# A change to a kernel

A Trainium2 kernel in Tile for eight cores. Each change is traced through the code before it is run; then its result is given, and at the end why.

## The inputs

From the reference program:

~~~python
D_MODEL = 1024
BATCH = 1
SEQ = 512
DEPTH = 2
GRID_W = 64
CTX_LEN = 256
D_MIX = D_MODEL
N_GROUPS_MIX = 4
GROUP_W = D_MIX // N_GROUPS_MIX
D_FF = 4 * D_MODEL
NORM_EPS = 1e-6
GN_EPS = 1e-5
CONV_K = 31
CONV_NORM_GROUPS = 4
RW_HEAD = 64
RW_HEADS = GROUP_W // RW_HEAD
RW_DECAY_LORA = 64
RW_A_LORA = 64
RW_GATE_LORA = 128
RW_LNX_EPS = 64e-5
POOL_WINDOWS = (2, 4, 8, 16)
POOL_CH = GROUP_W // len(POOL_WINDOWS)
MLA_HEADS = 4
MLA_NOPE = 64
MLA_ROPE = 32
MLA_V = 64
MLA_Q_RANK = 256
MLA_KV_RANK = 128
ROPE_BASE = 10000.0
Q_BLOCK = 128
N_CONV_IN = 2 * GROUP_W
N_POOL_IN = GROUP_W
N_Q_IN = MLA_Q_RANK
N_RW_IN = 3 * GROUP_W + RW_GATE_LORA + 2 * RW_DECAY_LORA + 2 * RW_A_LORA
N_KV_IN = MLA_KV_RANK + MLA_ROPE
OFF_POOL = N_CONV_IN
OFF_Q = OFF_POOL + N_POOL_IN
OFF_RW = OFF_Q + N_Q_IN
OFF_KV = OFF_RW + N_RW_IN
P_IN = OFF_KV + N_KV_IN
RW_R = 0
RW_K = GROUP_W
RW_V = 2 * GROUP_W
RW_G = 3 * GROUP_W
RW_W = RW_G + RW_GATE_LORA
RW_A = RW_W + 2 * RW_DECAY_LORA
~~~

The reference program's inputs, by name, type and shape, before any split over the cores:

~~~text
x: bfloat16 [1, 512, 1024]
c: bfloat16 [1, 1024]
ctx: bfloat16 [1, 256, 1024]
c_ctx: bfloat16 [1024]
ada_w: bfloat16 [2, 1024, 6144]
ada_b: bfloat16 [2, 6144]
norm1_g: bfloat16 [2, 1024]
norm2_g: bfloat16 [2, 1024]
w_in: bfloat16 [2, 1024, 2336]
w_out: bfloat16 [2, 1024, 1024]
conv_dw: bfloat16 [2, 31, 256]
conv_db: bfloat16 [2, 256]
conv_gn_g: bfloat16 [2, 256]
conv_gn_b: bfloat16 [2, 256]
conv_pw: bfloat16 [2, 256, 256]
pool_w: bfloat16 [2, 4, 64, 64]
pool_scale: bfloat16 [2, 256]
rw_mu_prev: bfloat16 [2, 1152]
rw_mu_next: bfloat16 [2, 1152]
rw_w0: bfloat16 [2, 2, 256]
rw_w2: bfloat16 [2, 2, 64, 256]
rw_a0: bfloat16 [2, 2, 256]
rw_a2: bfloat16 [2, 2, 64, 256]
rw_g2: bfloat16 [2, 128, 256]
rw_kk: bfloat16 [2, 256]
rw_ka: bfloat16 [2, 256]
rw_rk: bfloat16 [2, 4, 64]
rw_lnx_g: bfloat16 [2, 256]
rw_lnx_b: bfloat16 [2, 256]
mla_qn_g: bfloat16 [2, 256]
mla_wuq: bfloat16 [2, 256, 384]
mla_kvn_g: bfloat16 [2, 128]
mla_wukv: bfloat16 [2, 128, 512]
mlp_w1: bfloat16 [2, 1024, 4096]
mlp_w2: bfloat16 [2, 4096, 1024]
final_g: bfloat16 [1024]
~~~

## The kernel

This version passes the check below. Parts that the changes do not touch are left out, as marked.

~~~python
import contextlib
import numpy as np
import ml_dtypes
import concourse.bass as bass
from concourse import mybir
F = mybir.ActivationFunctionType
A = mybir.AluOpType
AX = mybir.AxisListType
BF = mybir.dt.bfloat16
F32 = mybir.dt.float32
G8 = [list(range(8))]
ALL8 = ("core_a", "core_b", "hbm")
HD = ("core_a", "core_b")
CDEC = 0.5 * float(np.exp(-0.5))
def input_shard_spec():
    return {
        "x": (None, ALL8, None),
        "ctx": (None, ALL8, None),
        "ada_w": (None, None, ALL8),
        "ada_b": (None, ALL8),
        "mlp_w1": (None, None, ALL8),
        "mlp_w2": (None, ALL8, None),
# ... lines 23 to 54 left out
        inv = np.zeros((128, 2, 96))
# ... lines 56 to 62 left out
        hp = (c // 2) % 2
        cf[c, 64 * hp:64 * hp + 64, 258] = 1.0
    return cb.astype(ml_dtypes.bfloat16), cf
def bc(ap, axis, n):
    a = ap.unsqueeze(axis)
    shp = list(a.shape)
    shp[axis] = n
    return a.broadcast_to(shp)
def kernel(tc, ins, outs):
    nc = tc.nc
    V, S, P, T, DQ = nc.vector, nc.scalar, nc.gpsimd, nc.tensor, nc.sync
# ... lines 74 to 79 left out
    QS = [slice(0, 64), slice(64, 128)]
    MAN = {mybir.EngineType.PE, mybir.EngineType.DVE, mybir.EngineType.Activation, mybir.EngineType.Pool}
    MAN2 = {mybir.EngineType.PE, mybir.EngineType.DVE, mybir.EngineType.Activation}
    SYNC = mybir.DependencyInfo(mybir.DependencyClass.Sync, mybir.DependencyReason.DATA)
    hd64 = (pid // 2) * 64
    d64 = (pid % 2) * 64
    with tc.sbuf_pool(name="sb", bufs=1) as sb, tc.psum_pool(name="pA", bufs=4) as pA, \
            tc.psum_pool(name="pB", bufs=2) as pB, tc.psum_pool(name="pC", bufs=2) as pC:
        def st(name, shape, dt=BF, tag=None):
            return sb.tile(list(shape), dt, name=name, tag=tag or name)
        def pa(dt=F32):
            return pA.tile([128, 512 if dt == F32 else 1024], dt, tag="a", name="psa")
        def pb(dt=F32):
            return pB.tile([128, 512 if dt == F32 else 1024], dt, tag="b", name="psb")
        def pc(dt=F32):
            return pC.tile([128, 512 if dt == F32 else 1024], dt, tag="c", name="psc")
        def mm(out, lhsT, rhs, start=True, stop=True):
            return T.matmul(out, lhsT, rhs, start=start, stop=stop, skip_group_check=True)
        def tr(out, in_, ident):
            return T.transpose(out, in_, ident)
        def act(out, in_, f, **k):
            return S.activation(out, in_, f, **k)
        def tt(out, a, b, op, eng=None):
            return (eng or V).tensor_tensor(out=out, in0=a, in1=b, op=op)
        def ts(out, a, s1, s2, op0, op1=A.bypass, eng=None):
            return (eng or V).tensor_scalar(out, a, s1, s2, op0, op1)
        def stt(out, a, s, b, op0, op1):
            return V.scalar_tensor_tensor(out=out, in0=a, scalar=s, in1=b, op0=op0, op1=op1)
        def exchange(pairs):
            with tc.collective(replica_groups=G8, shared_outs=[o for o, _, _ in pairs], sems=1) as cc:
                (recv,) = cc.sems
                inc = 0
                for o, i, k in pairs:
                    inc += cc.remote_dma_broadcast_einops(o, i, remote_sem=recv, **k)
                cc.wait_inc(recv, inc, acquire=[o for o, _, _ in pairs])
        cin = st("cin", [16, 128])
        DQ.dma_start(out=cin[0:8, :], in_=ins["c"][0].rearrange("(k p) -> k p", p=128))
        S.dma_start(out=cin[8:16, :], in_=ins["c_ctx"][:].rearrange("(k p) -> k p", p=128))
        ident = st("ident", [128, 128])
        S.dma_start(out=ident[:], in_=id_d[:, :])
        r128 = lambda ap: ap.rearrange("l (k p) -> k l p", p=128)
        RA = st("prowA", [32, 2, 128])
# ... lines 122 to 125 left out
        S.dma_start(out=RA[16:22], in_=r128(ins["ada_b"]))
        S.dma_start(out=RA[0:8], in_=r128(ins["norm1_g"]))
        S.dma_start(out=RA[8:16], in_=r128(ins["norm2_g"]))
# ... lines 129 to 137 left out
        TRI = cb[:, 0:128]
# ... lines 139 to 142 left out
        I2 = cb[:, 448:512]
# ... lines 144 to 187 left out
        SEG = ((0, 0, 64), (1, 64, 96))
        def load_params():
            R = st("prow", [85, 2, 128])
# ... lines 191 to 201 left out
            SW = {}
# ... lines 203 to 228 left out
        def load_poolw():
            for g in range(4):
                o = 64 * (g % 2)
                DQ.dma_start(out=SW["poolw"][o:o + 64, :, g // 2, o:o + 64], in_=ins["pool_w"][:, g].rearrange("l p c -> p l c"))
        def conv_diags(l, eng):
            cvd = st("cvd", [128, 62, 64])
            for j in range(0, 62, 16):
                n = min(16, 62 - j)
                tt(cvd[:, j:j + n, :], bc(I2, 1, n), bc(pars[:, l, j:j + n], 2, 64), A.mult, eng=eng)
            return cvd
        def load_in(l, dep=None):
            W = {}
            wi = ins["w_in"][l].rearrange("(k p) c -> p k c", p=128)
            W["rwg"] = st("w_rwg", [128, 8, 1152])
            for k in range(0, 8, 2):
                later(dep, W["rwg"][:, k:k + 2, :], wi[:, k:k + 2, 1024:2176])
            W["qkv"] = st("w_qkv", [128, 8, 416])
            later(dep, W["qkv"][:, :, 0:256], wi[:, :, 768:1024])
            later(dep, W["qkv"][:, :, 256:416], wi[:, :, 2176:2336])
            for nm in ("w2d", "a2d", "w0", "poolw"):
                W[nm] = SW[nm][:, l]
            return W
        def load_cp(l, W):
            wi = ins["w_in"][l].rearrange("(k p) c -> p k c", p=128)
            W["cp"] = st("w_cp", [128, 8, 768], tag="big2")
            for k in range(0, 8, 4):
                DQ.dma_start(out=W["cp"][:, k:k + 4, :], in_=wi[:, k:k + 4, 0:768])
        def later(dep, out, in_):
            d = DQ.dma_start(out=out, in_=in_)
            if dep is not None:
                tc.add_manual_dep(d.ins, dep.ins.name, SYNC, reason="weights behind the exchange")
        def load_mix(l, W, dep):
            W["wukv"] = st("wukv", [128, 512])
            later(dep, W["wukv"][:], ins["mla_wukv"][l])
            W["wuq"] = st("wuq", [128, 2, 384])
            later(dep, W["wuq"][:], ins["mla_wuq"][l].rearrange("(k p) c -> p k c", p=128))
            W["g2"] = st("g2", [128, 256])
            later(dep, W["g2"][:], ins["rw_g2"][l])
            W["pw"] = st("pw", [128, 2, 256])
            later(dep, W["pw"][:], ins["conv_pw"][l].rearrange("(k p) c -> p k c", p=128))
        def load_out(l, W, dep):
            W["out"] = st("w_out", [128, 8, 1024])
            wo = ins["w_out"][l].rearrange("(k p) c -> p k c", p=128)
            for k in range(0, 8, 2):
                later(dep, W["out"][:, k:k + 2, :], wo[:, k:k + 2, :])
        def load_mlp(l, W, dep):
            W["w1"] = st("w1", [128, 8, 512])
            w1 = ins["mlp_w1"][l].rearrange("(k p) c -> p k c", p=128)
            W["w2"] = st("w2", [128, 4, 1024])
            w2 = ins["mlp_w2"][l].rearrange("(k p) c -> p k c", p=128)
            for k in range(2):
                later(dep, W["w1"][:, 4 * k:4 * k + 4, :], w1[:, 4 * k:4 * k + 4, :])
            for k in range(2):
                later(dep, W["w2"][:, 2 * k:2 * k + 2, :], w2[:, 2 * k:2 * k + 2, :])
        def ada(l):
# ... lines 284 to 301 left out
            return m6, gm
        def rms_rep(n, pool=pa):
            sq = st("sq", [128, 8, 96])
            act(sq[:, :, 0:n], x[:, :, 0:n], F.Square)
# ... lines 306 to 317 left out
        def norm_mod(dst, pieces, gmi, m6, jb, n, done, lo=None):
# ... lines 319 to 323 left out
            R = rms_rep(n)
# ... lines 325 to 337 left out
            return last
        def resid(po, m0, nm, a0, pc, m6, jg):
            tmp = st("rtmp", [128, 8, 64], F32, tag="hid")
            for s, a, b in pc:
                t = tmp[:, 0:nm, 0:b - a]
                xs = x[:, m0:m0 + nm, a:b]
                tt(t, po[:, :, a - a0:b - a0], bc(m6[:, jg, m0:m0 + nm, s], 2, b - a), A.mult)
                last = tt(xs, xs, t, A.add)
            return last
        def layer(l, W, m6, gm, hooks):
            NT = 96 if l == 0 else 64
            HT = NT // 2
# ... lines 350 to 352 left out
            NB = 3 if l == 0 else 2
# ... lines 354 to 360 left out
            def fm(ps, j, w):
                for k in range(8):
                    wk = w(k)
                    if len(wk.shape) == 2:
                        mm(ps[:, 96 * j:96 * j + 96], wk, h[:, k, :], start=(k == 0), stop=(k == 7))
                    else:
                        for a in range(2):
                            mm(ps[64 * a:64 * a + 64, 96 * j:96 * j + 96], wk[:, a], h[:, k, :], start=(k == 0), stop=(k == 7))
# ... lines 369 to 397 left out
            with (tc.issue_after(hooks["prev"].ins) if hooks["prev"] else contextlib.nullcontext()):
                dgs = []
                for g in range(3):
                    M = 128
# ... lines 402 to 421 left out
            def rope(dst, src, nh, n, tmpname, eng=V):
                t1 = st(tmpname + "a", [96, nh, 32], F32)
                t2 = st(tmpname + "b", [96, nh, 32], F32)
                tt(t1[0:n], src, bc(cosT[0:n], 1, nh), A.mult, eng=eng)
                for a in range(2):
                    for j in range(2):
                        o, q_ = 16 * a + 8 * j, 16 * a + 8 * (1 - j)
                        tt(t2[0:n, :, o:o + 8], src[:, :, q_:q_ + 8], bc(sinT[0:n, o:o + 8], 1, nh), A.mult, eng=eng)
                tt(dst, t1[0:n], t2[0:n], A.add, eng=eng)
            def stack(dst, src, lo_at, eng=V):
                hi = [j for j in range(3) if j != lo_at]
                for j in hi:
                    eng.tensor_copy(dst[:, :, j, :], src)
                tt(dst[:, :, lo_at, :], src, dst[:, :, hi[0], :], A.subtract, eng=eng)
            kv = {}
            def kv_thread():
# ... lines 438 to 448 left out
                QN = st("QN", [128, 3, 2, 96])
# ... lines 450 to 470 left out
            def own_thread():
                tcg = st("tcg", [128, 192], F32)
                act(tcg[:], p3_[:, 192:384], F.Tanh, scale=0.5)
                stt(own[:, 0:2, :].rearrange("p a t -> p (a t)"), tcg[:], 1.0, p3_[:, 0:192], A.add, A.mult)
                yield
                p4_ = pc()
                for a in range(2):
                    fm(p4_, a, lambda k: W["cp"][:, k, 512 + 128 * a:640 + 128 * a])
                fm(p4_, 2, lambda k: wr[:, k, 768:896])
                S.copy(own[:, 2:5, :].rearrange("p a t -> p (a t)"), p4_[:, 0:288])
                exchange([(Eall[:, 1:9], own[:], dict(repeat="R p f t -> S p R f t"))])
            def groupnorm(src_ps, eps, nm):
                s6 = st(nm + "s6", [96, 4, 6], F32)
                mv = st(nm + "mv", [96, 4, 2], F32)
                for g in range(4):
                    V.bn_stats(s6[0:NT, g, :], src_ps[:, 64 * g:64 * g + 64])
                    V.bn_aggr(mv[0:NT, g, :], s6[0:NT, g, :])
                ve = st(nm + "ve", [96, 4], F32)
                ts(ve[0:NT], mv[0:NT, :, 1], eps, None, A.add)
                rs = st(nm + "rs", [96, 4], F32)
                tt(rs[0:NT], ve[0:NT], mhalf[0:NT, 0:4], A.pow, eng=P)
                xh = st(nm + "xh", [96, 256])
                for g in range(4):
                    ts(xh[0:NT, 64 * g:64 * g + 64], src_ps[:, 64 * g:64 * g + 64], mv[0:NT, g, 0:1], rs[0:NT, g:g + 1], A.subtract, A.mult)
                return xh
# ... lines 496 to 500 left out
            def pool_thread():
                def nslot(s, a):
                    return Eall[:, bass.ds(pid + s, 1), :, a:a + 15].rearrange("p o f t -> p (o f) t")
# ... lines 504 to 529 left out
                    tt(win[:, a, 0:NB], win[:, a, 0:NB], iv, A.mult, eng=P)
                    tt(dl[:, a, 0:NB], win[:, a, 0:NB], up[:, a, 0:NB, 15:47], A.subtract, eng=P)
                yield
                pp = pc()
                for a in range(2):
                    mm(pp[:, 96 * a:96 * a + NT], W["poolw"][:, a, :], dl[:, a, 0:NB].rearrange("p b t -> p (b t)"))
                for a in range(2):
                    act(ypl[:, a, 0:NT], pp[:, 96 * a:96 * a + NT], F.Copy, scale=par[:, 68 + a:69 + a])
                yd["ypl"] = ypl
                yield
# ... lines 540 to 549 left out
                sgt = st("sgt", [128, 96])
                ts(sgt[:, 0:NT], tg[:, 0:NT], 0.5, 0.5, A.mult, A.add)
                yield
                pgt = pc()
                for a in range(2):
                    mm(pgt[:, 96 * a:96 * a + NT], W["g2"][:, 128 * a:128 * a + 128], sgt[:, 0:NT])
                gate = st("gate", [128, 2, 96])
                S.copy(gate[:, :, 0:NT], pgt[:, 0:192].rearrange("p (h t) -> p h t", t=96)[:, :, 0:NT])
                yd["gate"] = gate
            def conv_thread():
                cv = st("cv", [128, 2, 96])
                pcv = pc()
                for a in range(2):
                    for j in range(31):
                        for q in QS:
                            mm(pcv[q, 96 * a:96 * a + NT], hooks["cvd"][q, 2 * j + a, :], uc[q, a, 0:NB, j:j + 32], start=(j == 0), stop=(j == 30))
                        if j % 6 == 5:
                            yield
                    act(cv[:, a, 0:NT], pcv[:, 96 * a:96 * a + NT], F.Identity, scale=0.5, bias=par[:, 62 + a:63 + a])
                yield
                pt = pc(BF)
                for a in range(2):
                    tr(pt[0:NT, 128 * a:128 * a + 128], cv[:, a, 0:NT], ident[:])
                yield
                xh = groupnorm(pt[0:NT, 0:256], 1e-5, "cg_")
                yield
                pt2 = pc(BF)
                for a in range(2):
                    tr(pt2[:, 96 * a:96 * a + NT], xh[0:NT, 128 * a:128 * a + 128], ident[0:NT, 0:NT])
                gh = st("gh", [128, 4], F32)
                ts(gh[:], par[:, 64:68], 0.5, None, A.mult)
                yield
                zc = st("zc", [128, 2, 96], F32)
# ... lines 583 to 589 left out
                yield
                ycv = st("ycv", [128, 2, 96])
                for m in range(2):
                    pcv = pc()
                    for a in range(2):
                        mm(pcv[:, 0:NT], W["pw"][:, a, 128 * m:128 * m + 128], scv[:, a, 0:NT], start=(a == 0), stop=(a == 1))
                    S.copy(ycv[:, m, 0:NT], pcv[:, 0:NT])
                yd["ycv"] = ycv
            def att_thread():
                QN, ckv, ckt, krT = kv["t"]
# ... lines 600 to 608 left out
                def hilo(dst, ps, direct=False):
                    if direct:
                        S.copy(dst[0], ps)
                        tt(dst[1], ps, dst[0], A.subtract)
                        return
                    f = st("hlf", [128, 2, 96], F32, tag="tcg")
                    S.copy(f[:, :, 0:NT], ps)
                    S.copy(dst[0], f[:, :, 0:NT])
                    tt(dst[1], f[:, :, 0:NT], dst[0], A.subtract, eng=P)
# ... lines 618 to 655 left out
                for hh in range(4):
                    tr(pt[0:96, 96 * hh:96 * hh + NT], qst[0:NT, hh].rearrange("p a c -> p (a c)"), ident[0:NT, 0:NT])
                qrT = st("qrT", [96, 4, 96])
                V.tensor_copy(qrT[:, :, 0:NT], pt[0:96, 0:384].rearrange("p (h t) -> p h t", t=96)[:, :, 0:NT])
                PT = st("PT", [96, 8, 384], tag="hid")
                NP = 384 if l == 0 else 256
                def score(dst, n_, hh, t0, t1, r0, r1, k0, k1):
                    a, b = ((qab[:, 0, hh, t0:t1], ckv[:, r0:r1, 0, k0:k1]), (qab[:, 1, hh, t0:t1], ckv[:, r0:r1, 0, k0:k1]),
                            (qab[:, 0, hh, t0:t1], ckv[:, r0:r1, 1, k0:k1]), (qrT[:, hh, t0:t1], krT[:, r0:r1, k0:k1]))[n_]
                    return mm(dst, a, b, start=(n_ == 0), stop=(n_ == 3))
                def softmax(parts, name, pr):
                    mx = st("mx" + name, [128, 3], F32)
                    sm = st("sm" + name, [128, 3], F32)
                    for i, (ps, d) in enumerate(parts):
                        V.tensor_reduce(mx[:, i:i + 1], ps, AX.X, A.max)
                        yield
                    if len(parts) == 2:
                        tt(mx[:, 0:1], mx[:, 0:1], mx[:, 1:2], A.max)
                    ts(mx[:, 2:3], mx[:, 0:1], -sc, None, A.mult)
                    for i, (ps, d) in enumerate(parts):
                        act(d, ps.rearrange("p (r t) -> p r t", r=d.shape[1]), F.Exp, scale=sc, bias=mx[:, 2:3], accum_out=sm[:, i:i + 1])
                        yield
                    if len(parts) == 2:
                        tt(sm[:, 0:1], sm[:, 0:1], sm[:, 1:2], A.add)
                    V.reciprocal(sm[:, 2:3], sm[:, 0:1])
                    return sm[:, 2:3]
                def flip(pr, o):
                    pt = pb(BF)
                    for r in range(8):
                        tr(pt[0:96, 128 * r:128 * r + 128], pr[:, r, :], ident[:])
                    V.tensor_copy(PT[:, :, o:o + 128], pt[0:96, :].rearrange("p (r t) -> p r t", r=8))
                yield
                inv = {}
                for hp in range(2):
                    s1, s2 = pb(), pb()
                    for s_, r_ in ((s1, 0), (s2, 4)):
                        for n_ in range(4):
                            for e in range(2):
                                score(s_[64 * e:64 * e + 64, 0:384], n_, 2 * hp + e, 0, 64, r_, r_ + 4, 0, 96)
                            if n_ % 2:
                                yield
                    pr = sb.tile([128, 8, 96], BF, name="pr", tag="pr", bufs=2)
                    inv[hp] = yield from softmax([(s1[:, 0:384], pr[:, 0:4, :]), (s2[:, 0:384], pr[:, 4:8, :])], f"l{hp}", pr)
                    yield
                    flip(pr, 128 * hp)
                    yield
                if l == 0:
                    s1 = pb()
                    for hh in range(4):
                        pass
                    for n_ in range(4):
                        for hh in range(4):
                            score(s1[32 * hh:32 * hh + 32, 0:256], n_, hh, 64, 96, 0, 8, 64, 96)
                    yield
                    prc = sb.tile([128, 8, 96], BF, name="pr", tag="pr", bufs=2)
                    P.memset(prc[:], 0.0)
                    inv[2] = yield from softmax([(s1[:, 0:256], prc[:, :, 64:96])], "c", prc)
                    yield
                    flip(prc, 256)
                yield
                pol = pb()
                for r in range(8):
                    mm(pol[:, 0:NP], ckt[:, r, :], PT[:, r, 0:NP], start=(r == 0), stop=(r == 7))
                ol = st("ol", [128, 384])
                S.copy(ol[:, 0:NP], pol[:, 0:NP])
                yield
                yat = st("yat", [128, 2, 96])
                po = pb()
                for hp in range(2):
                    for e in range(2):
                        hh = 2 * hp + e
                        mm(po[64 * e:64 * e + 64, 64 * hp:64 * hp + 64], ol[:, 64 * hh:64 * hh + 64], wkv4[:, hh, 1, :])
                yield
                yt = st("yt", [128, 3, 64])
                for hp in range(2):
                    act(yt[:, hp, :], po[:, 64 * hp:64 * hp + 64], F.Copy, scale=inv[hp])
                if l == 0:
                    poc = pb()
                    for hh in range(4):
                        mm(poc[32 * hh:32 * hh + 32, 0:64], ol[:, 256 + 32 * hh:288 + 32 * hh], wkv4[:, hh, 1, :])
                    act(yt[:, 2, :], poc[:, 0:64], F.Copy, scale=inv[2])
                for hp in range(2):
                    pt = pb(BF)
                    for e in range(2):
                        q = slice(64 * e, 64 * e + 64)
                        tr(pt[q, 0:64], yt[q, hp, :], ident[q, q])
                    S.copy(yat[:, hp, 0:64], pt[:, 0:64])
                if l == 0:
                    pt = pb(BF)
                    tr(pt[0:64, 0:128], yt[:, 2, :], ident[:])
                    for hh in range(4):
                        S.copy(yat[64 * (hh % 2):64 * (hh % 2) + 64, hh // 2, 64:96], pt[0:64, 32 * hh:32 * hh + 32])
                yd["yat"] = yat
            def runs(r, g, o, n):
                if o + 128 * n <= 771:
                    return pb3[r, g, o:o + 128 * n].rearrange("q (i u) -> q i u", u=128)[:, :, 0:64]
                return pb3[r, g, o - 64:o - 64 + 128 * n].rearrange("q (i u) -> q i u", u=128)[:, :, 64:128]
            def shift2(g):
                z = [pa(), pa()]
                for i0, n, o in ((0, 2, 0), (2, 4, 257)):
                    for t in range(3):
                        for p in range(2):
                            for r in range(2):
                                mm(z[r][QS[p], 64 * i0:64 * i0 + 64 * n], dgs[g][QS[r], t, :], runs(QS[r], g, o + 64 * p + t, n), start=(t == 0), stop=(t == 2))
                return z
            lo = slice(64, 128)
            DM, DC = 0, 0
            wsrc = hooks["wsrc"]
            SVf = st("SVf", [128, 12, 64])
            SVb = st("SVb", [128, 12, 64])
            BV = st("BV", [128, 12, 64])
# ... lines 767 to 819 left out
            EC = st("EC", [64, 6, 2], F32)
            ECf = st("ECf", [64, 12], F32)
            ECb = st("ECb", [64, 12], F32)
            YB = st("YB", [64, 2, 12, 64])
            threads = dict(kv=kv_thread(), own=own_thread(), pool=pool_thread(), conv=conv_thread(), att=att_thread(), val=value_thread())
            def fill(nm, n=1):
                for _ in range(n):
                    if next(threads[nm], 0) == 0:
                        return
            def drain():
                for _ in range(64):
                    fill("att")
                    fill("conv")
                    fill("pool")
            fill("kv", 2)
            fill("own")
            zw, za = shift2(0)
            fill("kv")
            th = st("th", [128, 384])
            act(th[:], zw[:, 0:384], F.Tanh)
# ... lines 840 to 883 left out
            tt(dD[:], bc(I2, 1, 6), bc(D2[:], 2, 64), A.mult)
            fill("kv", 2)
            pD = pa()
            for q in QS:
                mm(pD[q, 0:384], ones64[q, :], dD[q].rearrange("p i t -> p (i t)"))
            fill("own")
            av = st("av", [128, 384], tag="sgw")
            ts(av[:], tha[:], 0.5, 0.5, A.mult, A.add)
            uv = st("uv", [128, 384], tag="th")
# ... lines 893 to 900 left out
            AR = st("AR", [128, 6, 2, 64])
            BK = st("BK", [128, 6, 2, 64])
            At = AR[:, :, 0, :]
            Rt = AR[:, :, 1, :]
            rkd = st("rkd", [128, 384])
            tt(rkd[:], zrs[:], kd[:], A.mult, eng=P)
            def warm(ps, n):
                for _ in range(n):
                    mm(ps[:, 0:512], ident[:], wsrc[:, 0:512])
            def mmp(d, lhsT, rhs, i0=0, n=6):
                ps = pa()
                w = rhs(0, QS[0]).shape[-1]
                warm(ps, d)
                for i in range(i0, i0 + n):
                    for q in QS:
                        first = mm(ps[q, w * (i - i0):w * (i - i0) + w], lhsT(i, q), rhs(i, q))
                if d < 0:
                    hooks["gathered"](first)
                return ps[:, 0:w * n].rearrange("p (i t) -> p i t", t=w)
            sel = lambda t: (lambda i, q: t[q, i, :])
            flat2 = lambda t: (lambda i, q: t[q, i].rearrange("p a t -> p (a t)"))
            Q = st("Q0", [128, 6, 64])
            U = st("U0", [128, 6, 64])
            Uo = st("Uo", [128, 6, 64])
            AA = st("AA", [128, 6, 128])
            Z = st("Z0", [128, 6, 128])
# ... lines 927 to 937 left out
            for hh in range(2):
# ... lines 939 to 942 left out
                S.copy(zraw[:, sl, :], pus[hh])
            tt(M1[:], Q[:], bc(I2, 1, 6), A.add)
            tt(Uo[:], zraw[:, :, 0:64], bc(mUo, 1, 6), A.mult, eng=P)
            tt(Z[:, :, 0:64], zraw[:, :, 64:128], bc(mINC, 1, 6), A.mult, eng=P)
            tt(AA[:, :, 64:128], AA[:, :, 64:128], bc(mQA[:, 64:128], 1, 6), A.mult, eng=P)
            def ev(name, ps, eng, add=None):
                t = st(name, [128, 6, 64], tag=dict(N1="U0", NT1="Q0", N2="U2", NT2="Q2", NT4="U4", M2="tha", M3="kkr").get(name, name))
                if add is not None:
                    tt(t[:], ps, add[:], A.add)
                elif eng is S:
                    S.copy(t[:], ps)
                else:
                    V.tensor_copy(t[:], ps)
                return t
            def zstep(lhsT, Zi, name, neg=False):
                Zn = st(name, [128, 6, 128], tag=dict(Z2="Z0").get(name, name))
                for hh in range(2):
                    sl = slice(3 * hh, 3 * hh + 3)
                    pz = mmp(DM if hh == 0 else 0, sel(lhsT), sel(Zi), 3 * hh, 3)
                    if neg:
                        stt(Zn[:, sl, :], Zi[:, sl, :], -1.0, pz, A.mult, A.subtract)
                    else:
                        tt(Zn[:, sl, :], pz, Zi[:, sl, :], A.add)
                return Zn
# ... lines 967 to 984 left out
            N, NT_ = ev("N1", pn, S), ev("NT1", pnt, V)
# ... lines 986 to 993 left out
            Z2 = zstep(NT_, Z1, "Z2")
            fill("val")
            fill("att")
            NT4 = ev("NT4", mmp(DM, sel(N2), sel(NT2)), S)
            fill("val")
            fill("pool")
            Z3 = zstep(NT2, Z2, "Z1")
            fill("val")
            Z = zstep(NT4, Z3, "Z2", neg=True)
            fill("val")
            fill("val")
            Wt = st("Wt", [128, 12, 128])
            Wv = Wt[:].rearrange("q (g i p) t -> q g i p t", p=2, g=2)
            pwg = []
            for g in range(2):
                pws = [pc(), pc()] if g else [pa(), pa()]
                for ii in range(3):
                    for p in range(2):
                        mm(pws[p][:, 128 * ii:128 * ii + 128], ident[:], base[:, 6 * g + 2 * ii + p, :], start=(ii == 0), stop=False)
                pwg.append(pws)
            for g in range(2):
                pws = pwg[g]
# ... lines 1016 to 1023 left out
            ob = [3, 2, 1, 0] + list(range(11, 3, -1))
            pys = [pa(), pa()]
            begun = set()
            FILL = [("val", "conv"), ("val", "att"), ("val", "att"), ("att", "conv"), ("att", "conv"), ("att", "conv"), ("att", "pool"), ("att", "conv"), ("att", "pool"), ("att", "conv"), ("att", "pool")]
            def y_part(c, lhsT, rhs):
                b = c // 6
                mm(pys[b][0:64, 64 * (c % 6):64 * (c % 6) + 64], lhsT, rhs, start=(b not in begun), stop=True)
                begun.add(b)
            for n in range(12):
                cf_, cb_ = of[n], ob[n]
                if n < 11:
# ... lines 1035 to 1038 left out
                    mm(pbk[0:64, 0:64], Wt[:, cb_, 64:128], SVb[:, cb_, :])
                    act(SVb[0:64, ob[n + 1], :], pbk[0:64, 0:64], F.Copy, scale=ECb[:, cb_:cb_ + 1])
                y_part(cf_, SVf[:, cf_, :], Wt[:, cf_, 0:64])
                y_part(cb_, SVb[0:64, cb_, :], Wt[0:64, cb_, 0:64])
                if n < 11:
                    fill(FILL[n][0])
                    fill(FILL[n][1])
            S.copy(YB[:, 0, 0:6, :].rearrange("p c t -> p (c t)"), pys[0][0:64, 0:384])
            V.tensor_copy(YB[:, 0, 6:12, :].rearrange("p c t -> p (c t)"), pys[1][0:64, 0:384])
            YR = st("YR", [64, 8, 2, 96])
            prs = [(YR[:, :, a, 0:64], YB[:, a, 4:12, :], dict(rearrange="R v S t -> S v R t")) for a in range(2)]
            if l == 0:
                prs += [(YR[:, :, a, 64:96], YB[:, a, 0:4, :].rearrange("v c (u t) -> v (c u) t", t=32),
                         dict(rearrange="R v S t -> S v R t")) for a in range(2)]
            ms_.__exit__(None, None, None)
            ms_ = tc.manual_schedule(engines=MAN2)
            ms_.__enter__()
            exchange(prs)
            drain()
            ycv, ypl, yat = yd["ycv"], yd["ypl"], yd["yat"]
            nm = 512 // NT if l else 4
            pos = []
            def out_part(po, m0, parts, first):
                for m in range(m0, m0 + nm):
                    for k, src in parts:
                        mm(po[:, NT * (m - m0):NT * (m - m0) + NT], W["out"][:, k, 128 * m:128 * m + 128], src[:, k % 2, 0:NT],
                           start=(first and m == m0 and k == 0), stop=(k == 3))
            for m0 in range(0, 8, nm):
                pos.append(pb())
                out_part(pos[-1], m0, ((0, ycv), (1, ycv), (4, ypl), (5, ypl), (6, yat), (7, yat)), True)
            ms_.__exit__(None, None, None)
            yrp = pa()
            for hh in range(4):
                for d in range(2):
                    mm(yrp[0:NT, 64 * hh:64 * hh + 64], YR[:, 2 * hh + d, 0, 0:NT], I2[0:64, :], start=(d == 0), stop=(d == 1))
            xhr = groupnorm(yrp[0:NT, 0:256], 64e-5, "rg_")
            pbs = pa()
            for hh in range(4):
                for d in range(2):
                    mm(pbs[64 * (hh % 2):64 * (hh % 2) + 64, 96 * (hh // 2):96 * (hh // 2) + NT], I2[0:64, :], YR[:, 2 * hh + d, 1, 0:NT], start=(d == 0), stop=(d == 1))
            pt = pa(BF)
            for a in range(2):
                tr(pt[:, 96 * a:96 * a + NT], xhr[0:NT, 128 * a:128 * a + 128], ident[0:NT, 0:NT])
            yrw = st("yrw", [128, 2, 96])
            yrt = st("yrt", [128, 2, 96], F32)
            for a in range(2):
                act(yrt[:, a, 0:NT], pt[:, 96 * a:96 * a + NT], F.Identity, scale=par[:, 73 + a:74 + a], bias=par[:, 75 + a:76 + a])
                tt(yrt[:, a, 0:NT], yrt[:, a, 0:NT], pbs[:, 96 * a:96 * a + NT], A.add)
            tt(yrw[:, :, 0:NT], yrt[:, :, 0:NT], yd["gate"][:, :, 0:NT], A.mult)
            hooks["mixed"]()
            for i, po in enumerate(pos):
                out_part(po, nm * i, ((2, yrw), (3, yrw)), False)
                resid(po[:, 0:nm * NT].rearrange("p (m t) -> p m t", t=NT), nm * i, nm, 0, [sg for sg in SEG if sg[1] < NT], m6, 2)
            PCS = [[(0, 0, 48)], [(0, 48, 64), (1, 64, 96)]] if l == 0 else [[(0, 0, 32)], [(0, 32, 64)]]
            h2 = [st(f"h2_{c}", [128, 8, HT], tag=("kkn", "zks")[c]) for c in range(2)]
            NP8 = 64 * HT
            blk = [hflat[:, NP8 * c:NP8 * c + NP8].rearrange("p (r k t) -> p r k t", r=8, k=8) for c in range(2)]
            def send(c):
                exchange([(blk[c], h2[c][:], dict(repeat="R p k t -> S p R k t"))])
            n2last = norm_mod(lambda a, b: h2[a // HT][:, :, a % HT:a % HT + b - a], PCS, gm[:, 1], m6, 3, NT, send)
            hooks["normed2"](n2last)
            NC = 8 * HT
            hid = st("hid", [128, 4, 2, 8, HT])
            for c in range(2):
                for m in range(4):
# ... lines 1104 to 1108 left out
                    rl = sb.tile([128, 384], BF, name="rl", tag="rl", bufs=3)
# ... lines 1110 to 1136 left out
        def normed0(inst):
            with tc.issue_after(inst.ins):
                hk0["cvd"] = conv_diags(0, V)
        def gathered0(inst):
            load_out(0, W0, inst)
            aw1["t"] = st("ada_w", [128, 8, 768], tag="big2")
            src = ins["ada_w"][1].rearrange("(k p) c -> p k c", p=128)
            for m in range(3):
                later(inst, aw1["t"][:, :, 256 * m:256 * m + 256], src[:, :, 256 * m:256 * m + 256])
            load_mlp(0, W0, inst)
            nx["W"] = load_in(1, inst)
        def mixed0():
            nx["mod"] = ada(1)
        def gathered2_0(inst):
            load_mix(1, nx["W"], inst)
            load_out(1, nx["W"], inst)
        def normed2_0(inst):
            with tc.issue_after(inst.ins):
                hk1["cvd"] = conv_diags(1, V)
# ... lines 1156 to 1162 left out
        R = rms_rep(64)
# ... lines 1164 to 1168 left out
        pt = pa(BF)
# ... lines 1170 to 1177 left out
~~~

## The check

Each version is built for the chip and then run in the instruction-level simulator with its race detector on. The run must end, and the outputs must be finite and agree with the reference within bounds. A version can fail by a data race, a semaphore race, a deadlock, NaN or inf, wrong values, a read of memory that it has not written, or a refusal by the build. The simulator fills memory that was never written with NaN and refuses most reads of bytes that still belong to an earlier tile. Tile gives a tile its slot at its first write; tiles of one tag take their slots in the order in which the code first writes them, while other ready work may be reordered; a deadlock over slots is found when the kernel is built. The race detector takes semaphore waits and drains, with what follows from them, as order. Queue order serves between TensorE's matmuls and transposes, except in the row-tile case below; on another engine it does not order a compute instruction's write after an earlier compute instruction's read, whatever the distance. It also counts as data races, when nothing orders them, two engines on one PSUM bank and 32-partition quadrant, reads included; two matmuls from different row tiles of one tiling mode into one bank and quadrant; and two Pool instructions in which different Q7 cores both read or both write the same 16 partitions, the cores being counted from each operand's start partition. A wait on an engine's compute instruction covers its earlier compute instructions. Most reads of SBUF or PSUM bytes last written under another tensor's name are refused, padding included.

## Change 1, to the kernel above

~~~diff
--- before.py
+++ after.py
@@ -530,7 +530,7 @@
                     tt(win[:, a, 0:NB], win[:, a, 0:NB], iv, A.mult, eng=P)
                     tt(dl[:, a, 0:NB], win[:, a, 0:NB], up[:, a, 0:NB, 15:47], A.subtract, eng=P)
                 yield
-                pp = pc()
+                pp = pa()
                 for a in range(2):
                     mm(pp[:, 96 * a:96 * a + NT], W["poolw"][:, a, :], dl[:, a, 0:NB].rearrange("p b t -> p (b t)"))
                 for a in range(2):
@@ -550,7 +550,7 @@
                 sgt = st("sgt", [128, 96])
                 ts(sgt[:, 0:NT], tg[:, 0:NT], 0.5, 0.5, A.mult, A.add)
                 yield
-                pgt = pc()
+                pgt = pa()
                 for a in range(2):
                     mm(pgt[:, 96 * a:96 * a + NT], W["g2"][:, 128 * a:128 * a + 128], sgt[:, 0:NT])
                 gate = st("gate", [128, 2, 96])
@@ -567,13 +567,13 @@
                             yield
                     act(cv[:, a, 0:NT], pcv[:, 96 * a:96 * a + NT], F.Identity, scale=0.5, bias=par[:, 62 + a:63 + a])
                 yield
-                pt = pc(BF)
+                pt = pa(BF)
                 for a in range(2):
                     tr(pt[0:NT, 128 * a:128 * a + 128], cv[:, a, 0:NT], ident[:])
                 yield
                 xh = groupnorm(pt[0:NT, 0:256], 1e-5, "cg_")
                 yield
-                pt2 = pc(BF)
+                pt2 = pa(BF)
                 for a in range(2):
                     tr(pt2[:, 96 * a:96 * a + NT], xh[0:NT, 128 * a:128 * a + 128], ident[0:NT, 0:NT])
                 gh = st("gh", [128, 4], F32)
@@ -590,7 +590,7 @@
                 yield
                 ycv = st("ycv", [128, 2, 96])
                 for m in range(2):
-                    pcv = pc()
+                    pcv = pa()
                     for a in range(2):
                         mm(pcv[:, 0:NT], W["pw"][:, a, 128 * m:128 * m + 128], scv[:, a, 0:NT], start=(a == 0), stop=(a == 1))
                     S.copy(ycv[:, m, 0:NT], pcv[:, 0:NT])
@@ -658,7 +658,6 @@
                 qrT = st("qrT", [96, 4, 96])
                 V.tensor_copy(qrT[:, :, 0:NT], pt[0:96, 0:384].rearrange("p (h t) -> p h t", t=96)[:, :, 0:NT])
                 PT = st("PT", [96, 8, 384], tag="hid")
-                NP = 384 if l == 0 else 256
                 def score(dst, n_, hh, t0, t1, r0, r1, k0, k1):
                     a, b = ((qab[:, 0, hh, t0:t1], ckv[:, r0:r1, 0, k0:k1]), (qab[:, 1, hh, t0:t1], ckv[:, r0:r1, 0, k0:k1]),
                             (qab[:, 0, hh, t0:t1], ckv[:, r0:r1, 1, k0:k1]), (qrT[:, hh, t0:t1], krT[:, r0:r1, k0:k1]))[n_]
@@ -679,15 +678,29 @@
                         tt(sm[:, 0:1], sm[:, 0:1], sm[:, 1:2], A.add)
                     V.reciprocal(sm[:, 2:3], sm[:, 0:1])
                     return sm[:, 2:3]
-                def flip(pr, o):
-                    pt = pb(BF)
+                def flip(pr, o, pool):
+                    pt = pool(BF)
                     for r in range(8):
                         tr(pt[0:96, 128 * r:128 * r + 128], pr[:, r, :], ident[:])
                     V.tensor_copy(PT[:, :, o:o + 128], pt[0:96, :].rearrange("p (r t) -> p r t", r=8))
-                yield
-                inv = {}
-                for hp in range(2):
-                    s1, s2 = pb(), pb()
+                yat = st("yat", [128, 2, 96])
+                ol = st("ol", [128, 384])
+                yt = st("yt", [128, 3, 64])
+                yd["yat"] = yat
+                def out_rows(pool, c, n, inv, put):
+                    pol = pool()
+                    for r in range(8):
+                        mm(pol[:, 0:128], ckt[:, r, :], PT[:, r, 128 * c:128 * c + 128], start=(r == 0), stop=(r == 7))
+                    S.copy(ol[:, 128 * c:128 * c + 128], pol[:, 0:128])
+                    yield
+                    po = pool()
+                    for i in range(128 // n):
+                        mm(po[n * i:n * i + n, 0:64], ol[:, 128 * c + n * i:128 * c + n * i + n], wkv4[:, i if n == 32 else 2 * c + i, 1, :])
+                    act(yt[:, c, :], po[:, 0:64], F.Copy, scale=inv)
+                    yield
+                    put(pool(BF))
+                def pair(hp, sp, pool):
+                    s1, s2 = sp(), sp()
                     for s_, r_ in ((s1, 0), (s2, 4)):
                         for n_ in range(4):
                             for e in range(2):
@@ -695,57 +708,35 @@
                             if n_ % 2:
                                 yield
                     pr = sb.tile([128, 8, 96], BF, name="pr", tag="pr", bufs=2)
-                    inv[hp] = yield from softmax([(s1[:, 0:384], pr[:, 0:4, :]), (s2[:, 0:384], pr[:, 4:8, :])], f"l{hp}", pr)
+                    inv = yield from softmax([(s1[:, 0:384], pr[:, 0:4, :]), (s2[:, 0:384], pr[:, 4:8, :])], f"l{hp}", pr)
+                    flip(pr, 128 * hp, pool)
                     yield
-                    flip(pr, 128 * hp)
-                    yield
-                if l == 0:
-                    s1 = pb()
-                    for hh in range(4):
-                        pass
+                    def put(pt):
+                        for e in range(2):
+                            q = slice(64 * e, 64 * e + 64)
+                            tr(pt[q, 0:64], yt[q, hp, :], ident[q, q])
+                        S.copy(yat[:, hp, 0:64], pt[:, 0:64])
+                    yield from out_rows(pool, hp, 64, inv, put)
+                def context(pool):
+                    s1 = pool()
                     for n_ in range(4):
                         for hh in range(4):
                             score(s1[32 * hh:32 * hh + 32, 0:256], n_, hh, 64, 96, 0, 8, 64, 96)
                     yield
                     prc = sb.tile([128, 8, 96], BF, name="pr", tag="pr", bufs=2)
                     P.memset(prc[:], 0.0)
-                    inv[2] = yield from softmax([(s1[:, 0:256], prc[:, :, 64:96])], "c", prc)
+                    inv = yield from softmax([(s1[:, 0:256], prc[:, :, 64:96])], "c", prc)
+                    flip(prc, 256, pool)
                     yield
-                    flip(prc, 256)
-                yield
-                pol = pb()
-                for r in range(8):
-                    mm(pol[:, 0:NP], ckt[:, r, :], PT[:, r, 0:NP], start=(r == 0), stop=(r == 7))
-                ol = st("ol", [128, 384])
-                S.copy(ol[:, 0:NP], pol[:, 0:NP])
-                yield
-                yat = st("yat", [128, 2, 96])
-                po = pb()
-                for hp in range(2):
-                    for e in range(2):
-                        hh = 2 * hp + e
-                        mm(po[64 * e:64 * e + 64, 64 * hp:64 * hp + 64], ol[:, 64 * hh:64 * hh + 64], wkv4[:, hh, 1, :])
-                yield
-                yt = st("yt", [128, 3, 64])
-                for hp in range(2):
-                    act(yt[:, hp, :], po[:, 64 * hp:64 * hp + 64], F.Copy, scale=inv[hp])
+                    def put(pt):
+                        tr(pt[0:64, 0:128], yt[:, 2, :], ident[:])
+                        for e in range(2):
+                            S.copy(yat[64 * e:64 * e + 64, :, 64:96], pt[0:64, 0:128].rearrange("p (h e t) -> p h e t", e=2, t=32)[:, :, e, :])
+                    yield from out_rows(pool, 2, 32, inv, put)
+                threads["h0"] = pair(0, pb, pb)
+                threads["h1"] = pair(1, pc, pc)
                 if l == 0:
-                    poc = pb()
-                    for hh in range(4):
-                        mm(poc[32 * hh:32 * hh + 32, 0:64], ol[:, 256 + 32 * hh:288 + 32 * hh], wkv4[:, hh, 1, :])
-                    act(yt[:, 2, :], poc[:, 0:64], F.Copy, scale=inv[2])
-                for hp in range(2):
-                    pt = pb(BF)
-                    for e in range(2):
-                        q = slice(64 * e, 64 * e + 64)
-                        tr(pt[q, 0:64], yt[q, hp, :], ident[q, q])
-                    S.copy(yat[:, hp, 0:64], pt[:, 0:64])
-                if l == 0:
-                    pt = pb(BF)
-                    tr(pt[0:64, 0:128], yt[:, 2, :], ident[:])
-                    for hh in range(4):
-                        S.copy(yat[64 * (hh % 2):64 * (hh % 2) + 64, hh // 2, 64:96], pt[0:64, 32 * hh:32 * hh + 32])
-                yd["yat"] = yat
+                    threads["hc"] = context(pb)
             def runs(r, g, o, n):
                 if o + 128 * n <= 771:
                     return pb3[r, g, o:o + 128 * n].rearrange("q (i u) -> q i u", u=128)[:, :, 0:64]
@@ -759,7 +750,7 @@
                                 mm(z[r][QS[p], 64 * i0:64 * i0 + 64 * n], dgs[g][QS[r], t, :], runs(QS[r], g, o + 64 * p + t, n), start=(t == 0), stop=(t == 2))
                 return z
             lo = slice(64, 128)
-            DM, DC = 0, 0
+            DM, DC, RWO = 0, 0, 4
             wsrc = hooks["wsrc"]
             SVf = st("SVf", [128, 12, 64])
             SVb = st("SVb", [128, 12, 64])
@@ -826,11 +817,6 @@
                 for _ in range(n):
                     if next(threads[nm], 0) == 0:
                         return
-            def drain():
-                for _ in range(64):
-                    fill("att")
-                    fill("conv")
-                    fill("pool")
             fill("kv", 2)
             fill("own")
             zw, za = shift2(0)
@@ -886,7 +872,6 @@
             pD = pa()
             for q in QS:
                 mm(pD[q, 0:384], ones64[q, :], dD[q].rearrange("p i t -> p (i t)"))
-            fill("own")
             av = st("av", [128, 384], tag="sgw")
             ts(av[:], tha[:], 0.5, 0.5, A.mult, A.add)
             uv = st("uv", [128, 384], tag="th")
@@ -904,6 +889,7 @@
             Rt = AR[:, :, 1, :]
             rkd = st("rkd", [128, 384])
             tt(rkd[:], zrs[:], kd[:], A.mult, eng=P)
+            fill("own")
             def warm(ps, n):
                 for _ in range(n):
                     mm(ps[:, 0:512], ident[:], wsrc[:, 0:512])
@@ -945,6 +931,7 @@
             tt(Uo[:], zraw[:, :, 0:64], bc(mUo, 1, 6), A.mult, eng=P)
             tt(Z[:, :, 0:64], zraw[:, :, 64:128], bc(mINC, 1, 6), A.mult, eng=P)
             tt(AA[:, :, 64:128], AA[:, :, 64:128], bc(mQA[:, 64:128], 1, 6), A.mult, eng=P)
+            fill("pool")
             def ev(name, ps, eng, add=None):
                 t = st(name, [128, 6, 64], tag=dict(N1="U0", NT1="Q0", N2="U2", NT2="Q2", NT4="U4", M2="tha", M3="kkr").get(name, name))
                 if add is not None:
@@ -996,12 +983,12 @@
             fill("att")
             NT4 = ev("NT4", mmp(DM, sel(N2), sel(NT2)), S)
             fill("val")
-            fill("pool")
             Z3 = zstep(NT2, Z2, "Z1")
             fill("val")
+            fill("conv")
             Z = zstep(NT4, Z3, "Z2", neg=True)
-            fill("val")
-            fill("val")
+            fill("val", 2)
+            fill("conv")
             Wt = st("Wt", [128, 12, 128])
             Wv = Wt[:].rearrange("q (g i p) t -> q g i p t", p=2, g=2)
             pwg = []
@@ -1024,7 +1011,7 @@
             ob = [3, 2, 1, 0] + list(range(11, 3, -1))
             pys = [pa(), pa()]
             begun = set()
-            FILL = [("val", "conv"), ("val", "att"), ("val", "att"), ("att", "conv"), ("att", "conv"), ("att", "conv"), ("att", "pool"), ("att", "conv"), ("att", "pool"), ("att", "conv"), ("att", "pool")]
+            FILL = [("val", "conv"), ("val", "att"), ("h0",), ("h0",), ("h0",), ("h0", "pool"), ("h0", "conv"), ("h0", "conv", "pool"), ("h0", "conv"), ("h0", "conv", "pool"), ("h0", "conv", "conv")]
             def y_part(c, lhsT, rhs):
                 b = c // 6
                 mm(pys[b][0:64, 64 * (c % 6):64 * (c % 6) + 64], lhsT, rhs, start=(b not in begun), stop=True)
@@ -1041,10 +1028,33 @@
                 y_part(cf_, SVf[:, cf_, :], Wt[:, cf_, 0:64])
                 y_part(cb_, SVb[0:64, cb_, :], Wt[0:64, cb_, 0:64])
                 if n < 11:
-                    fill(FILL[n][0])
-                    fill(FILL[n][1])
+                    for nm in FILL[n]:
+                        fill(nm)
             S.copy(YB[:, 0, 0:6, :].rearrange("p c t -> p (c t)"), pys[0][0:64, 0:384])
             V.tensor_copy(YB[:, 0, 6:12, :].rearrange("p c t -> p (c t)"), pys[1][0:64, 0:384])
+            def rwkv_out_thread():
+                yrp = pa()
+                for hh in range(4):
+                    for d in range(2):
+                        mm(yrp[0:NT, 64 * hh:64 * hh + 64], YR[:, 2 * hh + d, 0, 0:NT], I2[0:64, :], start=(d == 0), stop=(d == 1))
+                xhr = groupnorm(yrp[0:NT, 0:256], 64e-5, "rg_")
+                yield
+                pbs = pa()
+                for hh in range(4):
+                    for d in range(2):
+                        mm(pbs[64 * (hh % 2):64 * (hh % 2) + 64, 96 * (hh // 2):96 * (hh // 2) + NT], I2[0:64, :], YR[:, 2 * hh + d, 1, 0:NT], start=(d == 0), stop=(d == 1))
+                yield
+                pt = pa(BF)
+                for a in range(2):
+                    tr(pt[:, 96 * a:96 * a + NT], xhr[0:NT, 128 * a:128 * a + 128], ident[0:NT, 0:NT])
+                yield
+                yrw = st("yrw", [128, 2, 96])
+                yrt = st("yrt", [128, 2, 96], F32)
+                for a in range(2):
+                    act(yrt[:, a, 0:NT], pt[:, 96 * a:96 * a + NT], F.Identity, scale=par[:, 73 + a:74 + a], bias=par[:, 75 + a:76 + a])
+                    tt(yrt[:, a, 0:NT], yrt[:, a, 0:NT], pbs[:, 96 * a:96 * a + NT], A.add)
+                tt(yrw[:, :, 0:NT], yrt[:, :, 0:NT], yd["gate"][:, :, 0:NT], A.mult)
+                yd["yrw"] = yrw
             YR = st("YR", [64, 8, 2, 96])
             prs = [(YR[:, :, a, 0:64], YB[:, a, 4:12, :], dict(rearrange="R v S t -> S v R t")) for a in range(2)]
             if l == 0:
@@ -1054,7 +1064,12 @@
             ms_ = tc.manual_schedule(engines=MAN2)
             ms_.__enter__()
             exchange(prs)
-            drain()
+            hooks["mixed"]()
+            threads["rwo"] = rwkv_out_thread()
+            for n in range(40):
+                for nm in ("h1", "h0", "hc", "conv", "pool", "rwo"):
+                    if nm in threads and (nm != "rwo" or n >= RWO):
+                        fill(nm)
             ycv, ypl, yat = yd["ycv"], yd["ypl"], yd["yat"]
             nm = 512 // NT if l else 4
             pos = []
@@ -1066,29 +1081,11 @@
             for m0 in range(0, 8, nm):
                 pos.append(pb())
                 out_part(pos[-1], m0, ((0, ycv), (1, ycv), (4, ypl), (5, ypl), (6, yat), (7, yat)), True)
-            ms_.__exit__(None, None, None)
-            yrp = pa()
-            for hh in range(4):
-                for d in range(2):
-                    mm(yrp[0:NT, 64 * hh:64 * hh + 64], YR[:, 2 * hh + d, 0, 0:NT], I2[0:64, :], start=(d == 0), stop=(d == 1))
-            xhr = groupnorm(yrp[0:NT, 0:256], 64e-5, "rg_")
-            pbs = pa()
-            for hh in range(4):
-                for d in range(2):
-                    mm(pbs[64 * (hh % 2):64 * (hh % 2) + 64, 96 * (hh // 2):96 * (hh // 2) + NT], I2[0:64, :], YR[:, 2 * hh + d, 1, 0:NT], start=(d == 0), stop=(d == 1))
-            pt = pa(BF)
-            for a in range(2):
-                tr(pt[:, 96 * a:96 * a + NT], xhr[0:NT, 128 * a:128 * a + 128], ident[0:NT, 0:NT])
-            yrw = st("yrw", [128, 2, 96])
-            yrt = st("yrt", [128, 2, 96], F32)
-            for a in range(2):
-                act(yrt[:, a, 0:NT], pt[:, 96 * a:96 * a + NT], F.Identity, scale=par[:, 73 + a:74 + a], bias=par[:, 75 + a:76 + a])
-                tt(yrt[:, a, 0:NT], yrt[:, a, 0:NT], pbs[:, 96 * a:96 * a + NT], A.add)
-            tt(yrw[:, :, 0:NT], yrt[:, :, 0:NT], yd["gate"][:, :, 0:NT], A.mult)
-            hooks["mixed"]()
+            yrw = yd["yrw"]
             for i, po in enumerate(pos):
                 out_part(po, nm * i, ((2, yrw), (3, yrw)), False)
                 resid(po[:, 0:nm * NT].rearrange("p (m t) -> p m t", t=NT), nm * i, nm, 0, [sg for sg in SEG if sg[1] < NT], m6, 2)
+            ms_.__exit__(None, None, None)
             PCS = [[(0, 0, 48)], [(0, 48, 64), (1, 64, 96)]] if l == 0 else [[(0, 0, 32)], [(0, 32, 64)]]
             h2 = [st(f"h2_{c}", [128, 8, HT], tag=("kkn", "zks")[c]) for c in range(2)]
             NP8 = 64 * HT
~~~

### Trace

**Step 1. The diff, hunk by hunk.**
- `pp`, `pgt`, conv's `pt` and `pt2`, and the last `pcv` move from tag "c" (2 slots) to tag "a" (4 slots). The first `pcv = pc()` of `conv_thread` is not in any hunk.
- `NP` goes. `flip` takes a pool. `yat`, `ol` and `yt` are created at the end of `att_thread`. `out_rows`, `pair` and `context` become generators, stored as threads h0 (pb), h1 (pc) and hc (pb).
- `RWO = 4` is added and `drain` removed.
- The second `fill("own")` moves behind `rkd`.
- `fill("pool")` is added after the `AA` mask and removed after `NT4`.
- `fill("conv")` is added after `Z3` and again after the last `zstep`, both ahead of `Wt` and `pwg`.
- `FILL` becomes tuples of varying length.
- `rwkv_out_thread` takes the old straight code. `hooks["mixed"]()` moves forward. A 40-round loop replaces `drain()`. The manual section ends after `resid`.

**Step 2. Tag "a" against `pys`.** `pys = [pa(), pa()]` holds at most two of the four "a" slots during the scan, leaving at least two. `pp` and `pgt` each live for one short group, written and read inside one fill. Conv's `pt` is reached only after 11 conv fills. Visible fills before the tail are 2 + 7 = 9 (`FILL` rows 0, 6, 7, 8, 9, and 10 twice). On that count `pt` is first written in the tail, after the `YB` copies have read `pys`. Pool's `pp` may fall inside the scan, and two slots serve it.

**Step 3. `pair`, softmax, `flip`.** For h0, `s1` and `s2` fill both "b" slots. `flip` asks for a third "b" tile, but both softmax Exp reads are emitted by then, so a slot has a release ahead of it in program order. `mx`, `sm` and `inv` stay per name: "l0", "l1", "c". `pr` has 2 buffers and three users. The second is `prc`, started with hc, while h0's `pr` may still be live. In tail round 0 the order is h1, h0, hc. h0 has had 9 fills: yields come at 4 score points, 2 reduces, 2 Exps, then after `flip`, which is the ninth. So h0's `pr` has had its last read before h1's Exp writes its own. hc takes the next buffer after that read, and this closes.

**Step 4. `out_rows`.** For c = 0 or 1, n = 64, the loop makes i = 0, 1 with head `2 * c + i`, and `ol` columns 128c + 64i. For c = 2, n = 32, it makes i = 0..3 with head i, and columns 256 + 32i. Both match the old formulas. `PT[:, r, 128 * c:...]` is written by that pair's own `flip(pr, 128 * hp, pool)`. The context `put` copies partitions 64e..64e+63 from PSUM partitions 0..63, column block (h, e, t), so head 2h + e goes to `yat[64e.., h]`. This equals the old four copies.

**Step 5. Do h0, h1 and hc exist when filled?** `fill("h0")` in row 2 needs `att_thread` to have ended. Two att fills are printed (after `Z2` and row 1). Att's body and some main-line fills lie in left-out lines, so the count cannot be formed and no finding rests on it.

**Step 6. The "own" move.** `exchange` for `Eall` goes out later, after `rkd`. The new first `fill("pool")` comes after `AA`'s mask and so behind it in program order. Its waits come from the dataflow on `Eall`. Part of `pool_thread` is left out.

**Step 7. The new conv fills: what do they hold?** The first visible `fill("conv")` now comes after `Z3`. It starts the generator:
`pcv = pc()`, then for a = 0, j = 0..5, matmuls into `pcv[q, 96 * a:96 * a + NT]`, yielding at `if j % 6 == 5`. The first matmul gives `pcv` one of the two "c" slots (`psum_pool(name="pC", bufs=2)`).
- Fill 1: a = 0, j 0..5.
- Fill 2 (after the last `zstep`): a = 0, j 6..11.
- Fill 5: a = 0, j 24..29. Fill 6: j = 30, the a = 0 `act`, then a = 1, j 0..5.
- Fill 10: a = 1, j 24..29. Fill 11: j = 30, then the a = 1 `act`, the last reader of `pcv`.
So after the two new fills `pcv` is unfinished, with nine fills still to come before its release.

**Step 8. What asks for "c" next?** Right after come `Wt` and the `pwg` loop:
`pws = [pc(), pc()] if g else [pa(), pa()]`.
For g = 0 two "a" slots are taken. For g = 1, ii = 0, p = 0, `mm(pws[0]...)` takes the second "c" slot. Then ii = 0, p = 1, `mm(pws[1]...)` is the first write of a third live "c" tile. Are there free slots? There are 2, held by `pcv` and `pws[0]`. `pws[0]` is still open: each group is issued with `stop=False`, and its completion and reads come in the second `for g in range(2)` loop, after this matmul. `pcv` is released only by the a = 1 `act` of fill 11, whose matmuls are issued in the scan loop and the tail.

**Step 9. Could TensorE run the remaining conv taps first?** `MAN` names PE, and the section later closed by `ms_.__exit__` before `MAN2` is entered is a manual schedule. Its opening is in left-out lines, but `MAN` is printed nowhere else in use and an `ms_` is open at the exit. With PE in code order, the `pws[1]` matmul waits for a slot. The conv matmuls that would free it stand behind it on the same queue, and so do the matmuls that finish `pws[0]`. That is a cycle.

**Step 10. Was it so before?** In the old code the first printed conv fill is `FILL[0]`, after `pwg` and its evacuation, so "c" held only `pws[0]` and `pws[1]` at that point. Had left-out lines started conv earlier, all 11 fills would have had to run before `pwg`, and the printed `FILL` rows and `drain` show conv being spread later. None of the changed `pc` to `pa` lines touches the first `pcv`. The disagreement is real and not an accounting slip.

**Step 11. The remaining places.** h1 in the tail takes "c" tiles `s1` in round 0 and `s2` in round 2, while conv's `pcv` is read last in round 1, so that place fits. `rwkv_out_thread` reads `YR` behind `exchange`'s acquire. `yd["gate"]` is set by pool, and `rwo`'s last fill is in round 7. The loop variable `nm` is reassigned by `nm = 512 // NT if l else 4` before its numeric use. `hooks["mixed"]` writes ada data ahead of the outputs. Ada's body is partly left out.

**Step 12. Weighing.** The "c" cycle of steps 7 to 9 is met in layer 0 on every schedule that keeps PE in code order. It involves three live tiles in two slots and is found when the kernel is built. The att count of step 5 remains unknown and could only fail differently. The forecast is a deadlock over the PSUM slots of tag "c".

Verdict before the run: it deadlocks (chance of passing: 7 in 100).

### Result

The version deadlocked.

~~~text
concourse.bass_interp.DeadlockException: Deadlock detected!
Tile psc_1339 (needed by I-1341, InstMatmult from kernel.py::97) is waiting for a slot of tag 'c' of pool 'pC' (bufs=2); all of that tag's slots are held by psc_1260, psc_1338.
If the tiles on a line above must be live at the same time, raise bufs= for their tag or give some of them another tag.
Core 0, ins I-1342, InstMatmult from kernel.py::97 deadlocked waiting for instruction I-1341, InstMatmult from kernel.py::97 to start in instruction I-1342
Core 0, ins I-1343, InstMatmult from kernel.py::97 deadlocked waiting for instruction I-1342, InstMatmult from kernel.py::97 to start in instruction I-1343
Core 0, ins I-1347, InstMatmult from kernel.py::97 deadlocked waiting for instruction I-1346, InstMatmult from concourse/kernels/
~~~

## Trying a fix

Steps 7 to 9 found this fault. In the message psc_1260 fits conv's first `pcv`, psc_1338 `pws[0]` and the waiting psc_1339 `pws[1]`, first written by I-1341; the last line is cut. Both early conv fills must follow `pwg`, yet stay ahead of the tail, where h1 needs "c" twice.

~~~diff
--- before.py
+++ after.py
@@ -986,8 +986,6 @@
             Z3 = zstep(NT2, Z2, "Z1")
             fill("val")
-            fill("conv")
             Z = zstep(NT4, Z3, "Z2", neg=True)
             fill("val", 2)
-            fill("conv")
             Wt = st("Wt", [128, 12, 128])
             Wv = Wt[:].rearrange("q (g i p) t -> q g i p t", p=2, g=2)
@@ -1012,5 +1010,5 @@
             pys = [pa(), pa()]
             begun = set()
-            FILL = [("val", "conv"), ("val", "att"), ("h0",), ("h0",), ("h0",), ("h0", "pool"), ("h0", "conv"), ("h0", "conv", "pool"), ("h0", "conv"), ("h0", "conv", "pool"), ("h0", "conv", "conv")]
+            FILL = [("val", "conv", "conv"), ("val", "att", "conv"), ("h0",), ("h0",), ("h0",), ("h0", "pool"), ("h0", "conv"), ("h0", "conv", "pool"), ("h0", "conv"), ("h0", "conv", "pool"), ("h0", "conv", "conv")]
             def y_part(c, lhsT, rhs):
                 b = c // 6
~~~

`pcv` is now first written after `pwg` has likely been read, as in the passing kernel. Nine conv fills still precede the tail: `pcv` is released in round 1, before h1 writes `s2` in round 2. Merely dropping two fills would move that release to round 3 and deadlock again. Risks are a slot or ordering fault hidden behind the first one, in the longer manual section or left-out lines; the printed slot counts favour a pass. Chance of passing: 72 in 100.

The patched version passed the check.

The run confirms that the slot deadlock is gone; the patched version was not run on a chip. The patch cures the fault but gives up the conv taps between `Z3` and `pwg`. "must follow `pwg`" is too strong: it rests on `pcv` and both g = 1 tiles staying on "c", with its two slots and this code order. "twice" is wrong: `pair(1, pc, pc)` also takes "c" for `flip` and `out_rows`. That `pwg` has been read by then is a guess at left-out lines. The two hunks were tested together.

## Why change 1 failed

The deciding rule is the slot count that `psum_pool(name="pC", bufs=2)` sets: every tile still open counts against it, and a release that stands later on a queue kept in code order cannot serve an earlier request. Before the change the first printed conv fill was `FILL[0]`, behind `pwg`, so `pcv` was not yet open on the printed lines when both g = 1 tiles took "c".

On a chip. The build stops while the instructions are being ordered, so no program exists and nothing reaches a chip.

The trace in hindsight. The forecast was right. Steps 7 and 8 decided it. Steps 8 and 9 leaned on left-out lines, for where `pws[0]` is finished and for where the manual section opens; the deadlock bears out that PE kept its order there. Step 10's view of earlier conv fills was limited to printed ones. Step 5's att count stayed open, and the patched version settles it only as far as its check goes. Step 11's account of the tail rests on nine conv fills before it, a number that the patched version keeps.

To carry over. When a generator's fills are moved across other code, list the tiles, in SBUF or PSUM, that it leaves open at each yield and add them, per tag, to the tiles that the code between fills holds at once. Where the sum exceeds `bufs`, some release must be able to come before the request in the order that the queues keep.
